# A change to a kernel

A Trainium2 kernel in raw Bass. Each change is traced through the code before it is run; then its result is given, and at the end why.

## The inputs

From the reference program:

~~~python
D_MODEL = 1024
BATCH = 1
SEQ = 1024
DEPTH = 1
GRID_W = 64
CTX_LEN = 256
D_MIX = D_MODEL
D_MLSTM = D_MIX // 2
D_CONV = D_MIX - D_MLSTM
M_HEADS = 4
V_DIM = D_MLSTM // M_HEADS
QK_DIM = V_DIM // 2
D_QK = M_HEADS * QK_DIM
N_GATES = 4 * M_HEADS
CHUNK = 128
CONV_WIDTH = 31
N_EXPERTS = 64
TOP_K = 8
D_EXPERT = D_MODEL // 4
D_SHARED = D_EXPERT
ROUTE_SCALE = 2.5
EXPERT_BLOCK = 128
EPS = 1e-6
IN_SPLITS = (D_QK, 2 * D_QK, 2 * D_QK + D_MLSTM, 2 * D_QK + 2 * D_MLSTM,
             2 * D_QK + 2 * D_MLSTM + N_GATES, 2 * D_QK + 2 * D_MLSTM + N_GATES + D_CONV)
D_IN = 2 * D_QK + 2 * D_MLSTM + N_GATES + 2 * D_CONV
CHUNK_2 = 64
LEFT_CHUNKS = 8
BAND = LEFT_CHUNKS + 1
ATTN_HEADS = 8
HEAD_DIM = 64
D_ATTN = ATTN_HEADS * HEAD_DIM
MAX_REL = 256
REL_FUTURE = CHUNK_2 - 1
N_REL = REL_FUTURE + MAX_REL + 1
D_SSM = D_MODEL // 2
SSM_GROUP = 16
SSM_GROUPS = D_SSM // SSM_GROUP
SSM_STATE = 64
STEP_MIN = 0.001
STEP_MAX = 0.1
N_BRANCH = 2
N_GROUPS = 4
TOP_K_2 = 2
def setup_inputs(seed=0):
    out = dict(first_inputs(seed))
    for name, value in second_inputs(seed + 1).items():
        if name != "x":
            out[name + "_2"] = value
    return out
def setup_inputs(seed=0):
    import zlib
    import numpy as np
    out = dict(_drawn_inputs(seed))
    spreads = {}
    factors = {'conv_ln_b': 2.819,
     'mix_norm_gain_2': 3.657,
     'b_gate_2': 8.0,
     'q_gain_2': 8.0,
     'k_gain_2': 5.985,
     'rel_bias_2': 5.44,
     'ssm_lambda_re_2': 64.0,
     'ssm_log_step_2': 18.887,
     'ssm_b_re_2': 31.728,
     'ssm_b_im_2': 24.624,
     'ssm_c_re_2': 28.848,
     'ssm_c_im_2': 24.952,
     'b_glu_2': 23.275,
     'group_bias_2': 46.705,
     'expert_bias_2': 33.413,
     'ssm_lambda_im_2': 6.289,
     'ffn_norm_gain_2': 4.721}
    for name, (base, spread) in spreads.items():
        noise = np.random.default_rng([zlib.crc32(name.encode()), seed]).standard_normal(out[name].shape)
        drawn = base * np.exp(spread * noise) if base else spread * noise
        out[name] = jnp.asarray(drawn.astype(out[name].dtype))
    for name, factor in factors.items():
        out[name] = (out[name] * factor).astype(out[name].dtype)
    return out
~~~

## The kernel

This version passes the check below. Parts that the changes do not touch are left out, as marked.

~~~python
import math
from contextlib import ExitStack
import concourse.bass as bass
from concourse import mybir
F32 = mybir.dt.float32
F32R = mybir.dt.float32r
I32 = mybir.dt.int32
ACT = mybir.ActivationFunctionType
ALU = mybir.AluOpType
AX_X = mybir.AxisListType.X
P = 128
D = 1024
KD = D // P
T = 1024
# ... lines 15 to 37 left out
        self.sem, self.n = nc.alloc_semaphore(name), 0
    def then(self, ins):
        self.n += 1
        return ins.then_inc(self.sem, 1)
# ... lines 42 to 51 left out
    sb = lambda name, shape, dt=F32: nc.alloc_sbuf_tensor(name, shape, dt)
    s.psum = nc.alloc_psum_tensor("psum", [P, 8 * 512], F32)
    s.bank = [s.psum[:, i * 512:(i + 1) * 512] for i in range(8)]
    s.ident = sb("ident", [P, P])
# ... lines 56 to 64 left out
    s.x_at = -(-nc.sbuf_base // 32) * 32
# ... lines 66 to 81 left out
def sem(s, name):
    s.sems.append(s.nc.alloc_semaphore(name))
    return s.sems[-1]
# ... lines 85 to 203 left out
        self.s, self.at, self.slots, self.part, self.gain_row = s, at, slots, part, gain_row
# ... lines 205 to 207 left out
    def load(self, pool):
        A, s = self.s.A, self.s
        src = A["w_ada"][0].rearrange("(h k p) n -> h p k n", p=P, h=2)
        for h in range(2):
            c0 = (2 + 3 * h) * D
            pool.dma_start(s.gpost[:, h, :], A["b_ada"][0:1, c0:c0 + D].to_broadcast([P, D])).then_inc(self.rows_in, 16)
        n_gain = 0
        for q in range(2 * self.TILES):
            j, kh = divmod(q, 2)
            if q >= 2:
                pool.wait_ge(self.ada_used, q - 1)
            c0 = 2 * D + j * 512
            pool.dma_start(self.slots[q % 2], src[kh][:, :, c0:c0 + 512]).then_inc(self.ada_in[q % 2], 16)
            if kh == 0 and (2 + j // 2) % 3 == 2:
                if n_gain:
                    pool.wait_ge(self.finished, n_gain if n_gain < 3 else self.TILES - 1)
                name = ("g_post_mix", "g_post_ffn")[n_gain // 2]
                pool.dma_start(self.gain_row[:, :], A[name][0:1, (j % 2) * 512:(j % 2) * 512 + 512].to_broadcast([P, 512])).then_inc(self.gain_in, 16)
                n_gain += 1
# ... lines 227 to 232 left out
        to = self.part[:, j % 2, :]
# ... lines 234 to 265 left out
def stage_norm(s, name, src, n_tiles, dst, gain, shift, loaded=None, rows_to=None, sums=None, keep=None):
# ... lines 267 to 273 left out
        normed, turned, moved_a, moved_v = (sem(s, f"{name}_{x}") for x in ("normed", "turned", "moved_a", "moved_v"))
# ... lines 275 to 342 left out
        turned, moved_a, moved_v, kept, src_kept, shift_set = (sem(s, f"{name}_{x}") for x in ("turned", "moved_a", "moved_v", "kept", "src_kept", "shift_set"))
        split = lambda x: x.rearrange("p (q k) -> p k q", k=KD)
        whole = lambda x: x.rearrange("p (k q) -> p k q", k=KD)
# ... lines 346 to 427 left out
    for j, before in reversed(list(enumerate((8, 10, 12, 14, 16, 18, 42, 45)))):
# ... lines 429 to 436 left out
    for kind, _, _ in plan:
        count[kind in by_act] += 1
        place.append(count[kind in by_act])
# ... lines 440 to 442 left out
        w_in = A["w_in"][0].rearrange("(k p) n -> p k n", p=P)
# ... lines 444 to 460 left out
                def load(slot, c0, signal, to=0, n=512):
                    for k in range(0, KD, 4):
                        sp.dma_start(ring[:, slot, k:k + 4, to:to + n], w_in[:, k:k + 4, c0:c0 + n]).then_inc(signal, 16)
# ... lines 464 to 676 left out
    sb = lambda name, shape: s.mixer.enter_context(nc.sbuf_tensor(name, shape, F32))
# ... lines 678 to 694 left out
    s.E, s.EM, s.MX, s.EI, s.EN, s.WS, s.EA = (sb(n, [P, STEPS, 2, H1]) for n in ("E", "EM", "MX", "EI", "EN", "WS", "EA"))
    s.M = sb("M", [P, STEPS + 1, 2, H1])
    s.NMT = sb("NMT", [NCOL, P])
def stage_mlstm(s):
# ... lines 699 to 709 left out
    with nc.sbuf_tensor("neg_mask", [P, 2, P], F32) as neg_mask, \
# ... lines 711 to 720 left out
        with nc.Block() as block:
# ... lines 722 to 790 left out
            def _(act):
# ... lines 792 to 800 left out
                for u, (j, d, h) in enumerate(units):
# ... lines 802 to 804 left out
                    if v >= 0:
# ... lines 806 to 808 left out
                        act.activation(inter[:, v % 2, :], s.bank[2 + v % 2][:, 256:256 + W], ACT.Copy,
                                       scale=s.EI[:, j, d, h:h + 1]).then_inc(inter_ready, 1)
# ... lines 811 to 865 left out
def stage_mix(s):
    nc, A = s.nc, s.A
    N = 512
    with nc.sbuf_tensor("sqh", [P, NT, D_V], F32) as sqh, nc.sbuf_tensor("norm_g", [P, D_V], F32) as norm_g, \
# ... lines 870 to 872 left out
        h_ready, turned, moved_v, moved_a = (sem(s, f"x_{x}") for x in ("h_ready", "turned", "moved_v", "moved_a"))
        mean_done, centred, squared, var_done, y_inv, y_root, y_ready = (sem(s, f"x_{x}") for x in ("mean_done", "centred", "squared", "var_done", "y_inv", "y_root", "y_ready"))
# ... lines 875 to 959 left out
class Post:
    def __init__(self, s, name, y, post, stack, loaded=None, x_back=None):
# ... lines 962 to 964 left out
        self.ss = stack.enter_context(s.nc.sbuf_tensor(f"{name}_pss", [P, NT], F32))
        self.summed, self.inverted, self.rooted, self.scaled, self.x_summed = (
            sem(s, f"{name}_p_{x}") for x in ("summed", "inverted", "rooted", "scaled", "x_summed"))
        self.added = [sem(s, f"{name}_p_added_{x}") for x in ("v", "p")]
    def scalar(self, act, t):
        one = self.ss[:, t:t + 1]
# ... lines 971 to 986 left out
    def vector(self, dve, t):
        one = self.ss[:, t:t + 1]
# ... lines 989 to 999 left out
def stage_out(s, name, src_T, src_low, w_src, post, x_src=None, bias_src=None, src_high=None):
    nc = s.nc
    with ExitStack() as stack:
        sb = lambda n, shape: stack.enter_context(nc.sbuf_tensor(f"{name}_{n}", shape, F32))
        with nc.sbuf_tensor(f"{name}_w_low", [P, KD, D], F32) as w_low:
            pass
        w, w_high = sb("w", [P, KD, D]), sb("w_high", [P, KD, D])
# ... lines 1007 to 1012 left out
        w_in = [sem(s, f"{name}_w_in{i}") for i in range(KD // 2)]
# ... lines 1014 to 1017 left out
        R = lambda ap: ap.bitcast(F32R)
# ... lines 1019 to 1022 left out
        with nc.Block() as block:
            @block.sync
            def _(sp):
                src = w_src.rearrange("(k p) n -> p k n", p=P)
# ... lines 1027 to 1076 left out
            def _(dve):
                for k in range(0, KD, 2):
                    src_part(dve, k)
                    dve.wait_ge(w_cut, k // 2 + 1)
                    dve.tensor_tensor(R(w_low[:, k:k + 2, :]), w[:, k:k + 2, :], w_high[:, k:k + 2, :], ALU.subtract).then_inc(w_ready, 1)
# ... lines 1082 to 1085 left out
                for i in range(2 * NT):
                    t, n = divmod(i, 2)
                    dve.wait_ge(done, i + 1)
                    if inline and n == 0 and t >= SLOTS:
                        dve.wait_ge(inline.added[t % 2], (t - SLOTS) // 2 + 1)
                    cols = slice(n * 512, (n + 1) * 512)
                    other = b[:, cols] if bias_src is not None else s.x[:, t, cols]
                    to = y[:, t % SLOTS, cols] if post is not None else s.x[:, t, cols]
# ... lines 1094 to 1097 left out
                    inline.vector(dve, NT - 1)
class Moe:
    def __init__(self, s, name, E, K, F):
        self.name, self.E, self.K, self.F = name, E, K, F
        self.NB = T * K // P + E
        nc = s.nc
# ... lines 1104 to 1129 stand in the diff
    with nc.sbuf_tensor("w_router", [P, KD, E], F32) as w, nc.sbuf_tensor("b_router", [P, E], F32) as b, \
            nc.sbuf_tensor("score", [P, NT, E], F32) as score, nc.sbuf_tensor("biased", [P, NT, E], F32) as biased, \
            nc.sbuf_tensor("rest", [P, NT, E], F32) as rest, nc.sbuf_tensor("top", [P, NT, 8], F32) as top, \
            nc.sbuf_tensor("wsum", [P, NT], F32) as wsum:
        w_in, logits_done, scored = sem(s, "r_w_in"), sem(s, "r_logits_done"), sem(s, "r_scored")
        with nc.Block() as block:
            @block.sync
            def _(sp):
                sp.dma_start(w[:, :, :], A["w_router"][0].rearrange("(p k) e -> p k e", p=P)).then_inc(w_in, 16)
                sp.dma_start(b[:, :], A["b_router"][0:1, :].to_broadcast([P, E])).then_inc(w_in, 16)
                shared.load(sp)
            @block.tensor
            def _(pe):
                pe.wait_ge(w_in, 32)
# ... lines 1144 to 1149 left out
            def _(act):
                act.wait_ge(logits_done, 1)
                act.activation(score[:, :, :], s.bank[0][:, :].rearrange("p (t e) -> p t e", e=E), ACT.Sigmoid).then_inc(scored, 1)
# ... lines 1153 to 1169 left out
def stage_dispatch(s, mo, gate, mask, start, idx_g, idx_s, row_w, side=None):
    nc = s.nc
    E, K, NB, name = mo.E, mo.K, mo.NB, mo.name
    with nc.sbuf_tensor(f"{name}_key", [P, NT, E], F32) as key, nc.sbuf_tensor(f"{name}_blocks", [P, E], F32) as blocks, \
            nc.sbuf_tensor(f"{name}_before", [P, NT + 1, E], F32) as before, nc.sbuf_tensor(f"{name}_ends", [P, E + 1], F32) as ends, \
            nc.sbuf_tensor(f"{name}_base", [P, E], F32) as base, nc.sbuf_tensor(f"{name}_keys", [P, NT, 8], F32) as keys, \
            nc.sbuf_tensor(f"{name}_dest", [P, NT, K], I32) as dest, nc.sbuf_tensor(f"{name}_pair", [P, NT, K, 3], F32) as pair, \
            nc.sbuf_tensor(f"{name}_hit", [P, E], F32) as hit, nc.sbuf_tensor(f"{name}_tok_i", [P, NT], I32) as tok_i, \
            nc.sbuf_tensor(f"{name}_empty_i", [P, P], I32) as empty_i, nc.sbuf_tensor(f"{name}_empty", [P, P, 3], F32) as empty, \
            nc.sbuf_tensor(f"{name}_back", [P, P, 3], F32) as back:
        ranks_done, keys_ready, empty_ready, table_set = (sem(s, f"{name}_{x}") for x in ("ranks_done", "keys_ready", "empty_ready", "table_set"))
        scattered, read_back, turned, iotas = (sem(s, f"{name}_{x}") for x in ("scattered", "read_back", "tab_turned", "iotas"))
        with nc.Block() as block:
            @block.gpsimd
# ... lines 1184 to 1190 stand in the diff
                    for k in range(K):
                        pool.indirect_dma_start(mo.table, bass.IndirectOffsetOnAxis(ap=dest[:, t, k:k + 1], axis=0),
                                                pair[:, t, k, :], None, bounds_check=NB * P - 1).then_inc(scattered, 16)
            @block.sync
            def _(sp):
                sp.wait_ge(empty_ready, 1)
                sp.dma_start(mo.table.rearrange("(b s) c -> b (s c)", s=P),
                             empty[0:NB, :, :].rearrange("b s c -> b (s c)")).then_inc(table_set, 16)
                for e in range(2):
                    mo.load(sp, e, e)
# ... lines 1201 to 1206 left out
            def _(pe):
                pe.matmul(s.bank[0][:, 0:NT * E], s.tri_le[:, :], mask[:, :, :].rearrange("p t e -> p (t e)"), start=True, stop=True)
                pe.matmul(s.bank[1][:, 0:NT * E], s.ones[:, :], mask[:, :, :].rearrange("p t e -> p (t e)"), start=True, stop=True).then_inc(ranks_done, 1)
# ... lines 1210 to 1212 left out
                for c in range(3):
                    last = pe.transpose(s.bank[2][:, c * P:c * P + NB], back[0:NB, :, c], s.ident[0:NB, 0:NB])
                last.then_inc(turned, 1)
            @block.scalar
            def _(act):
                if side:
                    side.scalar(act)
# ... lines 1220 to 1226 stand in the diff
                    for k in range(K):
                        c.then(dve.tensor_copy(pair[:, :, k, col], tok_i[:, :]))
                c.wait(dve)
                dve.tensor_copy(empty[:, :, 1], empty_i[:, :]).then_inc(empty_ready, 1)
                dve.wait_ge(ranks_done, 1)
                c.then(dve.memset(ends[:, 0:1], 0.0))
                c.then(dve.memset(blocks[:, :], 1.0))
                c.then(dve.memset(before[:, 0, :], 0.0))
                c.link(dve, dve.tensor_copy(before[:, 1:NT + 1, :], s.bank[1][:, 0:NT * E].rearrange("p (t e) -> p t e", t=NT)))
                for t in range(2, NT + 1):
                    c.link(dve, dve.tensor_tensor(before[:, t, :], before[:, t, :], before[:, t - 1, :], ALU.add))
# ... lines 1238 to 1246 left out
                for t in range(NT):
# ... lines 1248 to 1252 left out
                    dve.sem_inc(keys_ready, 1)
                    if side and t in side.AFTER:
                        side.multiply(dve, side.AFTER.index(t))
                if side:
                    side.vector(dve)
# ... lines 1258 to 1266 stand in the diff
    E, F, NB, name = mo.E, mo.F, mo.NB, mo.name
    KF = F // P
    R = lambda ap: ap.bitcast(F32R)
    with ExitStack() as stack:
# ... lines 1271 to 1296 stand in the diff
            with eng.Fori(0, E // 4 - 1) as ep:
                end = None
                for b in range(4):
                    end = one(4 * ep + b, b, ep, False, end)
            end = None
            for b in range(4):
                end = one(E - 4 + b, b, E // 4 - 1, b == 3, end)
# ... lines 1304 to 1315 stand in the diff
                    pool.tensor_copy(ig_now[:, :], idx_g[:, bass.ds(g, 1)]).then_inc(ig_set, 1)
                    pool.wait_ge(ig_set, g + 1)
# ... lines 1318 to 1464 stand in the diff
                        cut(e + 1, (b + 1) % 4)
                    lo = first_block(dve, e) if lo is None else lo
                    hi = first_block(dve, e + 1)
# ... lines 1468 to 1478 stand in the diff
    def __init__(self, s, mo, buffers):
        tensor = lambda n, shape: buffers.enter_context(s.nc.sbuf_tensor(n, shape, F32))
        self.s, self.mo = s, mo
        self.ws, self.wsd = tensor("ws", [P, 2, KD, F1]), tensor("wsd", [P, self.KF, D])
        self.silu, self.hid, self.y = tensor("sh_silu", [P, 2, 512]), tensor("sh_hid", [P, self.KF, T]), tensor("sh_y", [P, self.Y, D])
        self.w_in, self.gu_done, self.silu_ready, self.hid_ready, self.down_done, self.moved = (
            sem(s, f"sh_{x}") for x in ("w_in", "gu_done", "silu_ready", "hid_ready", "down_done", "moved"))
        self.stored = [sem(s, f"sh_stored{i}") for i in range(self.Y)]
    def load(self, sp):
        A = self.s.A
        for i, n in enumerate(("ws_gate", "ws_up")):
            src = A[n][0].rearrange("(p k) f -> p k f", p=P)
            sp.dma_start(self.ws[:, i, :, :], src).then_inc(self.w_in, 16)
        sp.dma_start(self.wsd[:, :, :], A["ws_down"][0].rearrange("(k p) d -> p k d", p=P)).then_inc(self.w_in, 16)
    def store(self, sp):
        for t in range(NT):
            sp.wait_ge(self.moved, 2 * (t + 1))
            sp.dma_start(self.mo.acc[t * P:(t + 1) * P, :], self.y[:, t % self.Y, :]).then_inc(self.stored[t % self.Y], 16)
        for slot in range(self.Y):
            sp.wait_ge(self.stored[slot], 16 * NT // self.Y)
    def tensor(self, pe):
        s, KF = self.s, self.KF
        pe.wait_ge(self.w_in, 48)
# ... lines 1502 to 1510 left out
        for i in range(2 * NT):
# ... lines 1512 to 1519 left out
            last.then_inc(self.down_done, 1)
    def scalar(self, act):
        for i in range(2 * self.KF):
            act.wait_ge(self.gu_done, 2 * i + 1)
# ... lines 1524 to 1526 left out
    def multiply(self, dve, i):
        n, f = divmod(i, self.KF)
        dve.wait_ge(self.gu_done, 2 * i + 2)
# ... lines 1530 to 1532 left out
    def vector(self, dve):
        for i in range(2 * NT):
            t, n = divmod(i, 2)
            dve.wait_ge(self.down_done, i + 1)
# ... lines 1537 to 1539 left out
def ffn1(s):
    nc, A = s.nc, s.A
    mo = Moe(s, "moe1", E1, TOP1, F1)
    gain, shift = (lambda k: s.mod[:, 3, k, 0:1]), (lambda k: s.mod[:, 2, k, 0:1])
    x_kept = nc.dram_tensor("x1_kept", (T, D), F32, kind="Internal").ap()
    stage_norm_rows(s, "norm_f", s.hT, gain, shift, mo.rows, x_kept)
# ... lines 1546 to 1553 stand in the diff
            shared = Shared(s, mo, routing)
            stage_route1(s, mo, gate, mask, shared)
            stage_dispatch(s, mo, gate, mask, start, idx_g, idx_s, row_w, shared)
        stage_experts(s, mo, start, idx_g, idx_s, row_w)
    with ExitStack() as stack:
        acc = stack.enter_context(nc.sbuf_tensor("acc_tok", [P, NT, D], F32))
        acc_in = [sem(s, f"acc1_in{t}") for t in range(NT)]
        x_back = [sem(s, f"x1_back{t}") for t in range(NT)]
        post = Post(s, "post_f", acc, 1, stack, x_back=x_back)
        with nc.Block() as block:
            @block.sync
            def _(sp):
                for t in range(NT):
                    sp.dma_start(acc[:, t, :], mo.acc[t * P:(t + 1) * P, :]).then_inc(acc_in[t], 16)
# ... lines 1568 to 1590 left out
N_REL = FUTURE + MAX_REL + 1
REXT = P - 1 + KEYS
GRP, SG, SP_ = 32, 16, 64
GG = GRP // 2
# ... lines 1595 to 1600 left out
class RelativeBias:
    LO = P - 1 - FUTURE
    def __init__(self, s, stack):
        self.s = s
        self.ext = s.nc.dram_tensor("rel_ext", (H2, REXT + 1), F32, kind="Internal")
        self.tile = stack.enter_context(s.nc.sbuf_tensor("bias2", [P, H2, KEYS], F32))
        self.row = stack.enter_context(s.nc.sbuf_tensor("rext", [H2, REXT + 1], F32))
        self.rel_in, self.ext_ready, self.stored, self.loaded = (sem(s, f"b_{x}") for x in ("rel_in", "ext_ready", "stored", "loaded"))
    def load(self, sp):
        sp.dma_start(self.row[:, self.LO:self.LO + N_REL], self.s.A["rel_bias_2"][0]).then_inc(self.rel_in, 16)
    def spread(self, sp):
# ... lines 1612 to 1614 left out
        src = self.ext.ap()
# ... lines 1616 to 1618 left out
    def extend(self, dve):
        row, lo, hi = self.row, self.LO, self.LO + N_REL
# ... lines 1621 to 1627 left out
class SsmParameters:
    LRE, LIM, STEP, MAG, ANG, SH, CH, AR, AI, FR, FI, T0, T1, T2, M8, NR = range(16)
    def __init__(self, s, stack):
        self.s = s
        sb = lambda name, shape: stack.enter_context(s.nc.sbuf_tensor(name, shape, F32))
# ... lines 1633 to 1660 left out
    def load(self, sp):
        A = self.s.A
        sp.dma_start(self.lam[:, 0, :], A["ssm_lambda_re_2"][0].rearrange("(g two) p -> g (two p)", two=2)).then_inc(self.ins, 16)
        sp.dma_start(self.lam[:, 1, :], A["ssm_lambda_im_2"][0].rearrange("(g two) p -> g (two p)", two=2)).then_inc(self.ins, 16)
        sp.dma_start(self.step2[:, :], A["ssm_log_step_2"][0].rearrange("(g two) -> g two", two=2)).then_inc(self.ins, 16)
        for r, n in enumerate(("ssm_b_re_2", "ssm_b_im_2")):
            sp.dma_start(self.B[:, r, :, :], A[n][0].rearrange("(g two) p c -> (two p) g c", two=2)).then_inc(self.b_in, 16)
        for r, n in enumerate(("ssm_c_re_2", "ssm_c_im_2")):
            src = A[n][0].rearrange("(g two) c p -> g c two p", two=2)
            for g in range(GG):
                q = (g % 8) * SG
                sp.dma_start(self.X[q:q + SG, 2 * r + g // 8, :].rearrange("c (two p) -> c two p", two=2), src[g]).then_inc(self.c_in, 16)
# ... lines 1673 to 1714 left out
        for part in TWO_PI:
# ... lines 1716 to 1752 left out
        for _ in range(3):
# ... lines 1754 to 1760 left out
def stage_qkv(s, qT, kT, v_tok, q_tok, k_tok, bias, ssm):
# ... lines 1762 to 1764 left out
    with nc.sbuf_tensor("w2_ring", [P, 2, KD, 512], F32) as ring, nc.sbuf_tensor("qk_ss", [P, 2, NT * H2], F32) as ss:
        w_ready = [sem(s, f"a_w{i}") for i in range(3)]
        done, copied_v, copied_a, squared, inverted, rooted = (sem(s, f"a_{x}") for x in ("done", "copied_v", "copied_a", "squared", "inverted", "rooted"))
        normed, turned, moved_v, moved_a = (sem(s, f"a_{x}") for x in ("normed", "turned", "moved_v", "moved_a"))
# ... lines 1769 to 1870 left out
        scored, biased, maxed, exped, turned, moved, attended, taken = (sem(s, f"t_{x}") for x in ("scored", "biased", "maxed", "exped", "turned", "moved", "attended", "taken"))
# ... lines 1872 to 1966 left out
        sb = lambda name, shape: ctx.enter_context(nc.sbuf_tensor(name, shape, F32))
# ... lines 1968 to 1983 left out
        sb = lambda name, shape: ctx.enter_context(nc.sbuf_tensor(name, shape, F32))
# ... lines 1985 to 2072 left out
    V, WT, TM, EC, ES, MG, R, SP, dskip = (t[n] for n in ("V", "WT", "TM", "EC", "ES", "MG", "R", "SP", "dskip"))
# ... lines 2074 to 2082 left out
    loc_done, rotated, sp_ready, y_done, y_ready, gelu_ready = (sem(s, f"u_{x}") for x in ("loc_done", "rotated", "sp_ready", "y_done", "y_ready", "gelu_ready"))
# ... lines 2084 to 2204 left out
def ssm2(s, parameters):
    nc = s.nc
    yT = s.x[:, 4:8, :]
    with ExitStack() as ctx:
        sb = lambda name, shape: ctx.enter_context(nc.sbuf_tensor(name, shape, F32))
# ... lines 2210 to 2216 left out
        t["R"] = sb("ssm_R", [P, 2, GG, NCH])
        t["rot"] = sb("ssm_rot", [P, 512])
        stage_ssm(s, t, yT)
def stage_branches(s, yaT, ysT, mT):
    nc, A = s.nc, s.A
    with nc.sbuf_tensor("h_high", [P, KD, T], F32) as h_high, nc.sbuf_tensor("gw_high", [P, 2, KD, 2, P], F32) as w_high, \
            nc.sbuf_tensor("wb_ring", [P, 2, KD, P], F32) as wb, \
            nc.sbuf_tensor("branch_sig", [P, 2, 2, 512], F32) as sig, nc.sbuf_tensor("branch_tmp", [P, 2, 512], F32) as tmp:
        w, w_low = (x[:, 0:4, :].rearrange("p a n -> p (a n)").rearrange("p (q k b c) -> p q k b c", q=2, k=KD, b=2)
# ... lines 2226 to 2231 left out
        R = lambda ap: ap.bitcast(F32R)
        with nc.Block() as block:
# ... lines 2234 to 2243 left out
            def _(pe):
                for i in range(2 * KD):
# ... lines 2246 to 2258 left out
                    for b in range(2):
                        for k in range(KD):
                            if i == 0 and b == 0:
                                pe.wait_ge(h_low_ready, k + 1)
                            high, low = R(w_high[:, m % 2, k, b, :]), R(w_low[:, m % 2, k, b, :])
# ... lines 2264 to 2269 left out
            def _(act):
                def cut(m):
                    act.wait_ge(w_ready[m % 2], 48 * (m // 2 + 1))
                    if m >= 2:
                        act.wait_ge(merged, 2 * (m - 1))
                    act.activation(R(w_high[:, m % 2]), w[:, m % 2], ACT.Copy).then_inc(w_cut, 1)
# ... lines 2276 to 2310 left out
def stage_route2(s, mo, gate, mask):
    nc, A = s.nc, s.A
    NL = NG2 + E2
    with nc.sbuf_tensor("w_r2", [P, KD, NL], F32) as w, nc.sbuf_tensor("b_r2", [P, NL], F32) as b, \
# ... lines 2315 to 2319 left out
        w_in, logits_done, to_exp, exped = (sem(s, f"q_{x}") for x in ("w_in", "logits_done", "to_exp", "exped"))
        one = lambda x, n: x.rearrange("p (t o) -> p t o", o=1).to_broadcast([P, NT, n])
        with nc.Block() as block:
# ... lines 2323 to 2343 left out
            def _(dve):
# ... lines 2345 to 2375 left out
                dve.sem_inc(to_exp, 1)
# ... lines 2377 to 2382 left out
                L(dve.tensor_tensor(gate[:, :, :], gate[:, :, :], one(sums[:, 0, :], E2), ALU.mult))
def ffn2(s):
    nc, A = s.nc, s.A
    mo = Moe(s, "moe2", E2, TOP2, F2)
    v = VEC["ffn_norm_gain_2"]
    gain = lambda k: s.vec[:, v + k:v + k + 1]
    stage_norm_rows(s, "norm_g", s.hT, gain, None, mo.rows, mo.acc)
    out_stored = sem(s, "out_stored")
# ... lines 2391 to 2398 stand in the diff
            stage_dispatch(s, mo, gate, mask, start, idx_g, idx_s, row_w)
        stage_experts(s, mo, start, idx_g, idx_s, row_w)
    with nc.Block() as block:
        @block.sync
        def _(sp):
            sp.dma_start(s.out[0], mo.acc[0:T, :]).then_inc(out_stored, 16)
            sp.wait_ge(out_stored, 16)
def block2(s):
    nc, A = s.nc, s.A
    x_kept = nc.dram_tensor("x2_kept", (T, D), F32, kind="Internal").ap()
# ... lines 2409 to 2451 left out
~~~

## The check

Each version is built for the chip and then run in the instruction-level simulator with its race detector on. The run must end, and the outputs must be finite and agree with the reference within bounds. A version can fail by a data race, a semaphore race, a deadlock, NaN or inf, wrong values, a read of memory that it has not written, or a refusal by the build. The simulator fills memory that was never written with NaN and refuses most reads of bytes that still belong to an earlier tile.

## Change 1, to the kernel above

~~~diff
--- before.py
+++ after.py
@@ -1104,26 +1104,28 @@
         self.rows = nc.dram_tensor(f"{name}_rows", (T, D), F32, kind="Internal").ap()
         self.acc = nc.dram_tensor(f"{name}_acc", (T + P, D), F32, kind="Internal").ap()
         self.table = nc.dram_tensor(f"{name}_table", (self.NB * P, 3), F32, kind="Internal").ap()
-    N_LOAD, RAW, HIGH = 3, 4, 2
+    RAW, HIGH = 4, 2
     GATE, UP, DOWN = slice(0, 2048), slice(2048, 4096), slice(4096, 6144)
     def hold_weights(self, s, buffers, w_gate, w_up, w_down):
         self.buffers = buffers
-        self.raw, self.low = [], []
-        self.w_in = [sem(s, f"{self.name}_w_in{r}") for r in range(self.RAW)]
+        self.raw_at = -(-s.nc.sbuf_base // 32) * 32
+        self.raw = []
+        self.gu_in = [sem(s, f"{self.name}_gu_in{r}") for r in range(self.RAW)]
+        self.dn_in = [sem(s, f"{self.name}_dn_in{r}") for r in range(self.RAW)]
         self.sources = (w_gate, w_up, w_down)
         for r in range(2):
             self.add_slot(s, r)
     def add_slot(self, s, r):
-        with s.nc.sbuf_tensor(f"{self.name}_low{r}", [P, 6144], F32) as low:
-            pass
-        self.low.append(low)
         self.raw.append(self.buffers.enter_context(s.nc.sbuf_tensor(f"{self.name}_raw{r}", [P, 6144], F32)))
+    def load_gate_up(self, sp, e, r):
+        for part, src in zip((self.GATE, self.UP), self.sources):
+            sp.dma_start(self.raw[r][:, part], src[bass.ds(e, 1), :, :].rearrange("o (p k) f -> p (o k f)", p=P)).then_inc(self.gu_in[r], 16)
+    def load_down(self, sp, e, r):
+        sp.dma_start(self.raw[r][:, self.DOWN].rearrange("p (k d) -> p k d", d=D),
+                     self.sources[2][bass.ds(e, 1), :, :].rearrange("o (k p) d -> p (o k) d", p=P)).then_inc(self.dn_in[r], 16)
     def load(self, sp, e, r):
-        w_gate, w_up, w_down = self.sources
-        for part, src in ((self.GATE, w_gate), (self.UP, w_up)):
-            sp.dma_start(self.raw[r][:, part], src[bass.ds(e, 1), :, :].rearrange("o (p k) f -> p (o k f)", p=P)).then_inc(self.w_in[r], 16)
-        sp.dma_start(self.raw[r][:, self.DOWN].rearrange("p (k d) -> p k d", d=D),
-                     w_down[bass.ds(e, 1), :, :].rearrange("o (k p) d -> p (o k) d", p=P)).then_inc(self.w_in[r], 16)
+        self.load_gate_up(sp, e, r)
+        self.load_down(sp, e, r)
 def stage_route1(s, mo, gate, mask, shared):
     nc, A = s.nc, s.A
     E = mo.E
@@ -1184,7 +1186,8 @@
             def _(pool):
                 pool.iota(tok_i[:, :], pattern=[[P, NT]], base=0, channel_multiplier=1).then_inc(iotas, 1)
                 pool.iota(empty_i[:, :], pattern=[[1, P]], base=T, channel_multiplier=0).then_inc(iotas, 1)
-                pool.iota(idx_s[:, 0:1], pattern=[[0, 1]], base=T, channel_multiplier=1).then_inc(iotas, 1)
+                pool.iota(idx_s[:, 0:2], pattern=[[0, 2]], base=T, channel_multiplier=1).then_inc(iotas, 1)
+                pool.iota(idx_s[:, NB + 2:NB + 3], pattern=[[0, 1]], base=T, channel_multiplier=1).then_inc(iotas, 1)
                 pool.wait_ge(table_set, 16)
                 for t in range(NT):
                     pool.wait_ge(keys_ready, t + 1)
@@ -1220,7 +1223,7 @@
             @block.vector
             def _(dve):
                 c = s.dve_c
-                dve.wait_ge(iotas, 3)
+                dve.wait_ge(iotas, 4)
                 c.then(dve.memset(empty[:, :, 0], float(T)))
                 c.then(dve.memset(empty[:, :, 2], 0.0))
                 for col in range(2):
@@ -1258,9 +1261,9 @@
                 dve.wait_ge(turned, 1)
                 c.then(dve.memset(idx_g[:, NB:NB + 2], T))
                 c.then(dve.tensor_copy(idx_g[:, 0:NB], s.bank[2][:, 0:NB]))
-                c.then(dve.tensor_copy(idx_s[:, 1:NB + 1], s.bank[2][:, P:P + NB]))
-                c.then(dve.memset(row_w[:, 0:1], 0.0))
-                c.then(dve.tensor_copy(row_w[:, 1:NB + 1], s.bank[2][:, 2 * P:2 * P + NB]))
+                c.then(dve.tensor_copy(idx_s[:, 2:NB + 2], s.bank[2][:, P:P + NB]))
+                c.then(dve.memset(row_w[:, 0:2], 0.0))
+                c.then(dve.tensor_copy(row_w[:, 2:NB + 2], s.bank[2][:, 2 * P:2 * P + NB]))
                 c.wait(dve)
 def stage_experts(s, mo, start, idx_g, idx_s, row_w):
     nc = s.nc
@@ -1271,26 +1274,27 @@
         sb = lambda n, shape, dt=F32: stack.enter_context(nc.sbuf_tensor(f"{name}_{n}", shape, dt))
         for r in range(2, mo.RAW):
             mo.add_slot(s, r)
-        raw, low, w_in = mo.raw, mo.low, mo.w_in
-        high = [nc.alloc_sbuf_tensor_at(f"{name}_high{h}", [P, 6144], F32, offset=s.x_at + h * 6144 * 4) for h in range(mo.HIGH)]
-        xg, y_blk = sb("xg", [P, D]), sb("y_blk", [P, D])
+        raw, RAW = mo.raw, mo.RAW
+        low = nc.alloc_sbuf_tensor_at(f"{name}_low", [P, RAW * 6144], F32, offset=mo.raw_at)
+        high = nc.alloc_sbuf_tensor_at(f"{name}_high", [P, mo.HIGH * 4096], F32, offset=s.x_at)
+        high_down = nc.alloc_sbuf_tensor_at(f"{name}_high_down", [P, RAW * 2048], F32, offset=s.x_at + mo.HIGH * 4096 * 4)
+        xg, y_blk = sb("xg", [P, D]), sb("y_blk", [P, 2 * D])
         xg_high, xg_low = sb("xg_high", [P, KD, P]), sb("xg_low", [P, KD, P])
         silu, hid = sb("silu", [P, F]), sb("hid", [P, F])
         hid_high, hid_low = sb("hid_high", [P, KF, P]), sb("hid_low", [P, KF, P])
-        ig_now, is_now = sb("ig_now", [P, 1], I32), sb("is_now", [P, 1], I32)
+        ig_now, is_now = sb("ig_now", [P, 1], I32), [sb(f"is_now{q}", [P, 1], I32) for q in range(2)]
         gathered, turned, xh_ready, xl_ready = (sem(s, f"{name}_{x}") for x in ("gathered", "turned", "xh_ready", "xl_ready"))
         gu_done, silu_ready, hid_ready, hid_turned = (sem(s, f"{name}_{x}") for x in ("gu_done", "silu_ready", "hid_ready", "hid_turned"))
-        hh_ready, hl_ready, down_done, y_ready, added = (sem(s, f"{name}_{x}") for x in ("hh_ready", "hl_ready", "down_done", "y_ready", "added"))
+        hh_ready, hl_ready, down_done, y_ready = (sem(s, f"{name}_{x}") for x in ("hh_ready", "hl_ready", "down_done", "y_ready"))
+        added = sem(s, f"{name}_added")
         w_high, w_low = sem(s, f"{name}_w_high"), sem(s, f"{name}_w_low")
-        ig_set, is_set, blank, y_zero, by_zero = (sem(s, f"{name}_{x}") for x in ("ig_set", "is_set", "blank", "y_zero", "by_zero"))
+        ig_set, is_set, blank, y_zero, banks_zero = (sem(s, f"{name}_{x}") for x in ("ig_set", "is_set", "blank", "y_zero", "banks_zero"))
         ig_seen, y_seen, w_seen = (sem(s, f"{name}_{x}") for x in ("ig_seen", "y_seen", "w_seen"))
         HEAD = 1
         bgu, bh, bx = s.bank[0], s.bank[2], s.bank[4:6]
         by = s.bank[6:8]
         both_y = s.psum[:, 6 * 512:8 * 512]
-        gate_up = lambda t, k: t[:, 0:4096].rearrange("p (u k f) -> p u k f", u=2, k=KD)[:, :, k, :]
-        down = lambda t, f, n: t[:, 4096 + f * D + n * 512:4096 + f * D + (n + 1) * 512]
-        PARTS = (mo.GATE, mo.UP, mo.DOWN)
+        of_k = lambda ap, k: ap.rearrange("p (u k f) -> p u k f", u=2, k=KD)[:, :, k, :]
         def first_block(eng, e):
             return eng.value_load(start[0:1, bass.ds(e, 1)], min_val=0, max_val=NB)
         def experts(eng, one):
@@ -1304,12 +1308,15 @@
         with nc.Block() as block:
             @block.sync
             def _(sp):
-                for e in range(2, mo.RAW):
+                for e in range(2, RAW):
                     mo.load(sp, e, e)
                 with sp.Fori(1, E // 4) as ep:
                     for b in range(4):
-                        sp.wait_ge(down_done, first_block(sp, 4 * ep + b - 3) + HEAD)
-                        mo.load(sp, 4 * ep + b, b)
+                        after = first_block(sp, 4 * ep + b - 3)
+                        sp.wait_ge(gu_done, after + HEAD)
+                        mo.load_gate_up(sp, 4 * ep + b, b)
+                        sp.wait_ge(down_done, after + 1 + HEAD)
+                        mo.load_down(sp, 4 * ep + b, b)
             @block.gpsimd
             def _(pool):
                 def gather(g):
@@ -1318,147 +1325,160 @@
                     pool.sem_inc(ig_seen, 1)
                     pool.indirect_dma_start(xg[:, :], None, mo.rows, bass.IndirectOffsetOnAxis(ap=ig_now[:, 0:1], axis=0),
                                             bounds_check=T - 1, oob_is_err=False).then_inc(gathered, 16)
-                def scatter(g):
-                    pool.wait_ge(added, 16 * (g + 1))
-                    pool.tensor_copy(is_now[:, :], idx_s[:, bass.ds(g, 1)]).then_inc(is_set, 1)
-                    pool.wait_ge(is_set, g + 1)
-                    pool.wait_ge(y_ready, g + 1)
+                def scatter(c, q, ready):
+                    pool.tensor_copy(is_now[q][:, :], idx_s[:, bass.ds(c, 1)]).then_inc(is_set, 1)
+                    pool.wait_ge(is_set, c + 1)
+                    pool.wait_ge(y_ready, ready)
+                    pool.wait_ge(added, 16 * (c + 2))
                     pool.sem_inc(y_seen, 1)
-                    pool.indirect_dma_start(mo.acc, bass.IndirectOffsetOnAxis(ap=is_now[:, 0:1], axis=0), y_blk[:, :], None,
+                    pool.indirect_dma_start(mo.acc, bass.IndirectOffsetOnAxis(ap=is_now[q][:, 0:1], axis=0), y_blk[:, q * D:(q + 1) * D], None,
                                             compute_op=ALU.add).then_inc(added, 16)
-                def one(g):
-                    scatter(g)
-                    pool.wait_ge(turned, 2 * (g + 2))
-                    pool.wait_ge(gathered, 16 * (g + 2))
-                    gather(g + 2)
-                def expert(e, b, ep, last, lo):
-                    lo = first_block(pool, e) if lo is None else lo
-                    hi = first_block(pool, e + 1)
-                    with pool.Fori(lo, hi) as g:
-                        one(g)
-                    return hi
                 pool.memset(xg[:, :], 0.0).then_inc(blank, 1)
                 pool.memset(y_blk[:, :], 0.0).then_inc(y_zero, 1)
                 pool.wait_ge(blank, 1)
                 gather(0)
                 pool.wait_ge(y_zero, 1)
-                pool.dma_start(mo.acc[T:T + P, :], y_blk[:, :]).then_inc(added, 16)
+                for i in range(2):
+                    if i:
+                        pool.wait_ge(added, 16)
+                    pool.dma_start(mo.acc[T + 64 * i:T + 64 * i + 64, :], y_blk[0:64, i * D:(i + 1) * D]).then_inc(added, 16)
                 pool.wait_ge(turned, 2)
                 pool.wait_ge(gathered, 16)
                 gather(1)
-                experts(pool, expert)
                 end = first_block(pool, E)
-                scatter(end)
-                pool.wait_ge(gathered, 16 * (end + 2))
-                pool.wait_ge(added, 16 * (end + 2))
+                pairs = end >> 1
+                with pool.Fori(0, pairs) as j:
+                    for q in range(2):
+                        g = 2 * j + q
+                        pool.wait_ge(turned, 2 * (g + 2))
+                        pool.wait_ge(gathered, 16 * (g + 2))
+                        gather(g + 2)
+                        scatter(g, q, g + 1)
+                scatter(2 * pairs, 0, 2 * pairs + 1)
+                scatter(2 * pairs + 1, 1, 2 * pairs + 2)
+                scatter(2 * pairs + 2, 0, end + 2)
+                pool.wait_ge(gathered, 32 * (pairs + 1))
+                pool.wait_ge(added, 16 * (2 * pairs + 5))
             @block.tensor
             def _(pe):
-                for counter in (gu_done, down_done):
+                slot_before = pe.alloc_register(f"{name}_slot_before")
+                for counter in (gu_done, down_done, hid_turned):
                     pe.sem_inc(counter, HEAD)
-                def turn(k):
-                    last = pe.transpose(bx[k // 4][:, (k % 4) * P:(k % 4 + 1) * P], xg[:, k * P:(k + 1) * P], s.ident[:, :])
-                    if k % 4 == 3:
-                        last.then_inc(turned, 1)
-                def one(g, r, h, e):
-                    w_hi, w_lo = high[h], low[r]
+                def turn():
+                    for k in range(KD):
+                        last = pe.transpose(bx[k // 4][:, (k % 4) * P:(k % 4 + 1) * P], xg[:, k * P:(k + 1) * P], s.ident[:, :])
+                        if k % 4 == 3:
+                            last.then_inc(turned, 1)
+                def down(g, r):
+                    pe.wait_ge(y_ready, g + 1)
+                    pe.wait_ge(hh_ready, g + 1)
+                    pe.wait_ge(hl_ready, g + 1)
+                    for f in range(KF):
+                        for n in range(2):
+                            w_hi = R(high_down[:, bass.ds(r * 2048 + (f * D + n * 512), 512)])
+                            w_lo = R(low[:, bass.ds(r * 6144 + (4096 + f * D + n * 512), 512)])
+                            pe.matmul(by[n][:, :], R(hid_high[:, f, :]), w_hi, start=(f == 0), stop=False)
+                            pe.matmul(by[n][:, :], R(hid_high[:, f, :]), w_lo, start=False, stop=False)
+                            last = pe.matmul(by[n][:, :], R(hid_low[:, f, :]), w_hi, start=False, stop=(f == KF - 1))
+                    last.then_inc(down_done, 1)
+                def one(g, b):
+                    w_hi, w_lo = high[:, (b % 2) * 4096:(b % 2 + 1) * 4096], low[:, b * 6144:b * 6144 + 4096]
+                    r = pe.snap(slot_before, min_val=0, max_val=RAW - 1)
                     pe.wait_ge(xh_ready, 2 * (g + 1))
                     pe.wait_ge(xl_ready, 2 * (g + 1))
                     to = bgu.rearrange("p (u f) -> p u f", u=2)
                     for k in range(KD):
                         x_hi, x_lo = R(xg_high[:, k, :]), R(xg_low[:, k, :])
-                        pe.matmul(to, x_hi, R(gate_up(w_hi, k)), start=(k == 0), stop=False)
-                        pe.matmul(to, x_hi, R(gate_up(w_lo, k)), start=False, stop=False)
-                        last = pe.matmul(to, x_lo, R(gate_up(w_hi, k)), start=False, stop=(k == KD - 1))
+                        pe.matmul(to, x_hi, R(of_k(w_hi, k)), start=(k == 0), stop=False)
+                        pe.matmul(to, x_hi, R(of_k(w_lo, k)), start=False, stop=False)
+                        last = pe.matmul(to, x_lo, R(of_k(w_hi, k)), start=False, stop=(k == KD - 1))
                     last.then_inc(gu_done, 1)
                     pe.wait_ge(gathered, 16 * (g + 2))
-                    for k in range(6):
-                        turn(k)
+                    turn()
+                    down(g, r)
                     pe.wait_ge(hid_ready, g + 1)
                     for f in range(KF):
                         last = pe.transpose(bh[:, f * P:(f + 1) * P], hid[:, f * P:(f + 1) * P], s.ident[:, :])
                     last.then_inc(hid_turned, 1)
-                    for k in range(6, KD):
-                        turn(k)
-                    pe.wait_ge(y_ready, g + 1)
-                    pe.wait_ge(w_low, 3 * e + 3)
-                    pe.wait_ge(hh_ready, g + 1)
-                    for f in range(KF):
-                        for n in range(2):
-                            pe.matmul(by[n][:, :], R(hid_high[:, f, :]), R(down(w_hi, f, n)), start=(f == 0), stop=False)
-                            pe.matmul(by[n][:, :], R(hid_high[:, f, :]), R(down(w_lo, f, n)), start=False, stop=False)
-                    pe.wait_ge(hl_ready, g + 1)
-                    for f in range(KF):
-                        for n in range(2):
-                            last = pe.matmul(by[n][:, :], R(hid_low[:, f, :]), R(down(w_hi, f, n)), start=False, stop=(f == KF - 1))
-                    last.then_inc(down_done, 1)
+                    pe.reg_mov(slot_before, b)
                 def expert(e, b, ep, last, lo):
                     lo = first_block(pe, e) if lo is None else lo
                     hi = first_block(pe, e + 1)
-                    pe.wait_ge(w_low, 3 * e + 2)
+                    pe.wait_ge(w_low, 3 * e + 3)
                     pe.sem_inc(w_seen, 1)
                     with pe.Fori(lo, hi) as g:
-                        one(g, b, b % mo.HIGH, e)
+                        one(g, b)
                     return hi
+                pe.reg_mov(slot_before, 0)
                 pe.wait_ge(gathered, 16)
-                for k in range(KD):
-                    turn(k)
+                turn()
                 experts(pe, expert)
+                down(first_block(pe, E), (E - 1) % RAW)
             @block.scalar
             def _(act):
-                def cut(e, r, ep, parts):
-                    act.wait_ge(w_in[r], 16 * mo.N_LOAD * (ep + 1))
-                    for part in parts:
-                        act.activation(R(high[r % mo.HIGH][:, part]), raw[r][:, part], ACT.Copy).then_inc(w_high, 1)
+                def cut(e, r, ep):
+                    act.wait_ge(mo.gu_in[r], 32 * (ep + 1))
+                    for part in (mo.GATE, mo.UP):
+                        at = (r % 2) * 4096 + part.start
+                        act.activation(R(high[:, at:at + 2048]), raw[r][:, part], ACT.Copy).then_inc(w_high, 1)
+                    act.wait_ge(mo.dn_in[r], 16 * (ep + 1))
+                    act.activation(R(high_down[:, r * 2048:(r + 1) * 2048]), raw[r][:, mo.DOWN], ACT.Copy).then_inc(w_high, 1)
                 def take(g, i):
                     act.wait_ge(turned, 2 * g + i + 1)
                     act.activation(R(xg_high[:, 4 * i:4 * i + 4, :]), bx[i].rearrange("p (k n) -> p k n", k=4), ACT.Copy).then_inc(xh_ready, 1)
                 def weigh(g):
                     act.wait_ge(down_done, g + HEAD)
                     act.wait_ge(added, 16 * (g + 1))
-                    act.activation(y_blk[:, :], both_y, ACT.Copy, scale=row_w[:, bass.ds(g, 1)]).then_inc(y_ready, 1)
+                    act.activation(y_blk[:, bass.ds((g & 1) * D, D)], both_y, ACT.Copy, scale=row_w[:, bass.ds(g, 1)]).then_inc(y_ready, 1)
+                def take_hidden(g):
+                    act.wait_ge(hid_turned, g + HEAD)
+                    act.activation(R(hid_high[:, :, :]), bh[:, 0:F].rearrange("p (k n) -> p k n", k=KF), ACT.Copy).then_inc(hh_ready, 1)
                 def one(g):
                     weigh(g)
+                    take_hidden(g)
                     act.wait_ge(gu_done, g + 1 + HEAD)
                     act.activation(silu[:, :], bgu[:, 0:F], ACT.Silu).then_inc(silu_ready, 1)
                     take(g + 1, 0)
-                    act.wait_ge(hid_turned, g + 1)
-                    act.activation(R(hid_high[:, :, :]), bh[:, 0:F].rearrange("p (k n) -> p k n", k=KF), ACT.Copy).then_inc(hh_ready, 1)
                     take(g + 1, 1)
                 def expert(e, b, ep, last, lo):
-                    r, er = (b + 1) % 4, ep + (b == 3)
                     if not last:
-                        cut(e + 1, r, er, PARTS[0:2])
+                        cut(e + 1, (b + 1) % 4, ep + (b == 3))
                     lo = first_block(act, e) if lo is None else lo
-                    if not last:
-                        act.wait_ge(down_done, lo + HEAD)
-                        cut(e + 1, r, er, PARTS[2:3])
                     hi = first_block(act, e + 1)
                     with act.Fori(lo, hi) as g:
                         one(g)
                     return hi
                 s.act_c.link(act, act.activation(silu[:, 0:P], s.ident[:, :], ACT.Silu))
-                cut(0, 0, 0, PARTS)
+                cut(0, 0, 0)
                 take(0, 0)
                 take(0, 1)
-                act.wait_ge(by_zero, 1)
+                act.wait_ge(banks_zero, 2)
+                act.wait_ge(y_zero, 1)
                 experts(act, expert)
-                weigh(first_block(act, E))
+                end = first_block(act, E)
+                weigh(end)
+                take_hidden(end)
+                weigh(end + 1)
             @block.vector
             def _(dve):
                 def cut(e, r):
-                    for i, part in enumerate(PARTS):
+                    for i, part in enumerate((mo.GATE, mo.UP, mo.DOWN)):
+                        at = r * 6144 + part.start
+                        hi = high_down[:, r * 2048:(r + 1) * 2048] if i == 2 else high[:, (r % 2) * 4096 + part.start:(r % 2) * 4096 + part.stop]
                         dve.wait_ge(w_high, 3 * e + i + 1)
-                        dve.tensor_tensor(R(low[r][:, part]), raw[r][:, part], high[r % mo.HIGH][:, part], ALU.subtract).then_inc(w_low, 1)
+                        dve.tensor_tensor(R(low[:, at:at + 2048]), raw[r][:, part], hi, ALU.subtract).then_inc(w_low, 1)
                 def take(g, i):
                     dve.wait_ge(xh_ready, 2 * g + i + 1)
                     k = slice(4 * i, 4 * i + 4)
                     dve.tensor_tensor(R(xg_low[:, k, :]), bx[i].rearrange("p (k n) -> p k n", k=4), xg_high[:, k, :], ALU.subtract).then_inc(xl_ready, 1)
+                def take_hidden(g):
+                    dve.wait_ge(hh_ready, g + 1)
+                    dve.tensor_tensor(R(hid_low[:, :, :]), bh[:, 0:F].rearrange("p (k n) -> p k n", k=KF), hid_high[:, :, :], ALU.subtract).then_inc(hl_ready, 1)
                 def one(g):
+                    take_hidden(g)
                     dve.wait_ge(silu_ready, g + 1)
                     dve.tensor_tensor(hid[:, :], bgu[:, F:2 * F], silu[:, :], ALU.mult).then_inc(hid_ready, 1)
                     take(g + 1, 0)
-                    dve.wait_ge(hh_ready, g + 1)
-                    dve.tensor_tensor(R(hid_low[:, :, :]), bh[:, 0:F].rearrange("p (k n) -> p k n", k=KF), hid_high[:, :, :], ALU.subtract).then_inc(hl_ready, 1)
                     take(g + 1, 1)
                 def expert(e, b, ep, last, lo):
                     if not last:
@@ -1468,11 +1488,13 @@
                     with dve.Fori(lo, hi) as g:
                         one(g)
                     return hi
-                dve.memset(both_y, 0.0).then_inc(by_zero, 1)
+                dve.memset(both_y, 0.0).then_inc(banks_zero, 1)
+                dve.memset(bh, 0.0).then_inc(banks_zero, 1)
                 cut(0, 0)
                 take(0, 0)
                 take(0, 1)
                 experts(dve, expert)
+                take_hidden(first_block(dve, E))
 class Shared:
     KF, Y = F1 // P, 4
     AFTER = (2, 4, 5, 6)
@@ -1546,8 +1568,8 @@
     with ExitStack() as tables:
         tab = lambda name, shape, dt: tables.enter_context(nc.sbuf_tensor(name, shape, dt))
         start = tab("start1", [P, mo.E + 1], I32)
-        idx_g, idx_s = tab("idx_g1", [P, mo.NB + 2], I32), tab("idx_s1", [P, mo.NB + 1], I32)
-        row_w = tab("row_w1", [P, mo.NB + 1], F32)
+        idx_g, idx_s = tab("idx_g1", [P, mo.NB + 2], I32), tab("idx_s1", [P, mo.NB + 3], I32)
+        row_w = tab("row_w1", [P, mo.NB + 2], F32)
         mo.hold_weights(s, tables, A["we_gate"][0], A["we_up"][0], A["we_down"][0])
         with ExitStack() as routing:
             gate, mask = (routing.enter_context(nc.sbuf_tensor(n, [P, NT, mo.E], F32)) for n in ("gate1", "mask1"))
@@ -2391,8 +2413,8 @@
     with ExitStack() as tables:
         tab = lambda name, shape, dt: tables.enter_context(nc.sbuf_tensor(name, shape, dt))
         start = tab("start2", [P, mo.E + 1], I32)
-        idx_g, idx_s = tab("idx_g2", [P, mo.NB + 2], I32), tab("idx_s2", [P, mo.NB + 1], I32)
-        row_w = tab("row_w2", [P, mo.NB + 1], F32)
+        idx_g, idx_s = tab("idx_g2", [P, mo.NB + 2], I32), tab("idx_s2", [P, mo.NB + 3], I32)
+        row_w = tab("row_w2", [P, mo.NB + 2], F32)
         mo.hold_weights(s, tables, A["w_e_gate_2"][0], A["w_e_up_2"][0], A["w_e_down_2"][0])
         with nc.sbuf_tensor("gate2", [P, NT, mo.E], F32) as gate, nc.sbuf_tensor("mask2", [P, NT, mo.E], F32) as mask:
             stage_route2(s, mo, gate, mask)
~~~

### Trace

1. Hunks in order.
- Moe: `w_in` splits into `gu_in` and `dn_in`; `raw_at` is recorded; the per-slot `low` tensors go.
- Dispatch: `idx_s` gets head columns 0:2 and tail column NB+2; `iotas` rises to 4; `idx_s` and `row_w` data shift to column 2.
- Experts buffers: `low` is one alias at `raw_at`; `high` is [P,8192] and `high_down` [P,8192] at `x_at`; `y_blk` doubles; `is_now` becomes two tensors.
- SP: loads are split, waiting on `gu_done` and `down_done`.
- Pool: a pair loop, a new `scatter`, two zeroing DMAs, three tail scatters.
- PE: `down` runs one block late, its slot taken from the register `slot_before`; `hid_turned` gets HEAD.
- ACT and DVE: `cut` is merged, `take_hidden` is added, `bh` is zeroed, tails are added.
- The tables in ffn1 and ffn2 widen.

2. Space and alias. `high` plus `high_down` is 64 KiB from `x_at`, against 48 KiB before. Which tensors lie there (x is [P,8,1024] fp32, 32 KiB; hT likely follows) is in left-out lines. `y_blk` grows by 4 KiB; the total cannot be formed. `low` needs raw0..3 contiguous from `raw_at`. Slots 2 and 3 are added after the routing tensors close, each slot is 24576 bytes, and the other `sb` tensors come later, so the offsets r*6144 match.

3. Register slot. `pe.snap(slot_before, ...)` is taken at the top of each `one`, and `reg_mov(slot_before, b)` comes at the end. For g=0, r=0, and `w_low >= 3` covers slot 0's down part. The final call `down(end, (E-1) % RAW)` uses slot 3, which is right only if the last expert owns a block. `dve.memset(blocks[:, :], 1.0)` and NB = T*K/P + E point to at least one block per expert; the remaining lines are left out.

4. Counting. With HEAD=1, `gu_done` is g+2 after gate/up of block g. `down(g)` handles block g-1 and leaves `down_done` at g+2. `hid_turned` is g+2 after the hid turn of g.
- `weigh(g)` waits `down_done >= g+1`, i.e. `down(g-1)`, block g-2. It scales by `row_w[g]`, which is data column g-2. These agree.
- `weigh(0)` and `weigh(1)` use weight 0 on finite banks: zeroed `both_y`, and `down(0)` on zero hid.
- `down(g)` waits `y_ready >= g+1`, so `weigh(g)` has read banks 6 and 7 before they are overwritten.
- `take_hidden(g)` waits `hid_turned >= g+1`, block g-1. For g=0 it reads `bh` after `banks_zero >= 2`.

5. Bank 2 and hid. The hid turn of g writes `bh` after `down(g)`, which waited `hh_ready` and `hl_ready >= g+1`, so both readers are done. `take_hidden(g+1)` overwrites `hid_high`, which `down(g)` reads. It waits on the hid turn of g, issued after `down(g)`, and the Trainium skill, TensorE page, states that matmuls start and end in program order. DVE's `hid_low` follows through `hh_ready`. DVE writes `hid` for g+1 after `take_hidden(g+1)`, hence after the turn of g. All closed.

6. Banks 4, 5 and 0. `turn()` in `one(g)` overwrites bx after `xh_ready` and `xl_ready >= 2(g+1)`. `take(g+1, 0)` on ACT overwrites `xg_high` after `turned >= 2g+3`, which follows gate/up of g. Gate/up of g+1 overwrites `bgu` after PE's `hid_ready >= g+1`. These hold.

7. Is `high` overwritten while PE reads it? `cut(e+1)` writes half (e+1)%2, last read by the gate/up of expert e-1. ACT has waited `gu_done` for that expert's last block in `one`. DVE's `cut(e-1)` read is covered through PE's `w_low >= 3(e-1)+3`. `high_down` slot (e+1)%4 was read for expert e-3, whose last down is `down(first(e-2))`. The `dn_in` wait follows SP's `down_done >= first(e-2)+2`, which is exactly that down. The old separate `down_done` wait is therefore replaced.

8. SP reloads. Expert n reuses the slot of n-4, with `after = first(n-3)`. The last gate/up of n-4 is block after-1, giving `gu_done` = after+1, matching `after + HEAD`. Its down is `down(after)`, giving after+2, also matching. Deadlock? ACT's `cut(n)` runs before the blocks of n-1. By then it has run `weigh(first(n-3))` and `take_hidden`, provided expert n-3 has a block, so `down(after)` can finish. With step 3's one-block minimum there is no cycle.

9. DMA semaphores with two in flight. The Trainium skill, DMA page, warns that a shared semaphore can be filled by a later DMA's partial counts. `gu_in` is waited at the full 32 and `dn_in` at 16 per round. On `added`, the second zeroing DMA waits 16, `scatter(0)` waits 32, and `scatter(c)` waits 16(c+2), meaning two zeroings plus c scatters. One DMA is in flight at a time, which also serialises the accumulates into `acc`.

10. `y_blk` halves. `weigh(g)` writes half g&1 after `added >= 16(g+1)`, i.e. two zeroings plus scatters 0..g-2. `scatter(g-2)` was the half's last reader. For g=0, the wait on 16 covers zeroing DMA 0, which reads half 0. For g=1, the wait on 32 covers DMA 1, which reads half 1. `act.wait_ge(y_zero, 1)` orders the memset. `scatter(c)` waits `y_ready >= c+1`.

11. `is_now[q]`. The copy in `scatter(c)` now comes before the `added` wait. Its previous reader is `scatter(c-2)`. `scatter(c-1)` waited `added >= 16(c+1)`, which includes c-2, earlier on Pool. Closed. `ig_now` is guarded by `gathered >= 16(g+2)`.

12. Tail. ACT weighs 0..end+1, so `y_ready` ends at end+2.
- end even, 2p=end: scatters end and end+1 wait end+1 and end+2. Scatter end+2 resends half 0 using `idx_s[end+2]`, which is block `end`, an empty block with dump rows T+s, or column NB+2 when end=NB, written by the new iota. It is finite and lands in dump rows.
- end odd, 2p=end-1: scatters end-1, end and end+1 run, the last with half (end+1)&1=0 and `y_ready >= end+2`.
- Final counts: 2+2p+3 DMAs give 16(2p+5); 2p+2 gathers give 32(p+1).

13. Gathers against PE. `one(g)` needs gather g+1, and the last block needs gather `end`. The loop issues up to 2p+1, which is end+1 (even) or end (odd). The loop's `turned >= 2(g+2)` at g=2p-1 needs `one(2p-1)`, which exists. In steady state gather(g+2) waits for the turn in `one(g)`, `scatter(g)` waits for `weigh(g)`, and `weigh(g)` needs `scatter(g-2)`. The chain is acyclic. Dynamic indices stay in bounds: `idx_s` up to NB+2 of NB+3, `row_w` up to end+1 ≤ NB+1, `idx_g` up to NB+1.

14. Operands. PE reads the moving operand at a register offset, and ACT has both a dynamic output and a dynamic scale. The Trainium skill does not say whether the builder accepts these. The DVE memset of PSUM is fp32, a legal dtype. Dynamic reads of `low` and `high_down` touch only slot r, ordered in steps 7 and 8.

15. Weighing. No printed line gives a fault. The riskiest new access is the late `down(g, r)` reading `low` and `high_down` against the reload and recut of that slot, closed by `sp.wait_ge(down_done, after + 1 + HEAD)`. The remaining risk lies in the dynamic operands, the snapped register and the 64 KiB at `x_at`. The forecast is a pass.

Verdict before the run: it passes the check (chance of passing: 62 in 100).

### Result

The version passed the check. It also gave the right result on a Trainium2 chip.

## Why change 1 passed

A near version failed with a data race:

~~~text
RaceCondition: Single-core race (core 0)
READ(moe1_acc) without proper synchronization with prior op WRITE(moe1_acc) that updates moe1_added0 to 32, but this READ only waited on moe1_added0 >= 16 since its last clear or decrement (1 increments before that are not counted). Both are SDMA packets (numbered per (queue, engine) ring, over the whole run, in the order their producers registered them): prior is packet #90 on SWDGE queue 0 (qPoolDynamic) engine 0; current is packet #92 on SWDGE queue 0 (qPoolDynamic) engine 0: same ring (engine 0), but no packet from #90 up to (not including) #92 carries DMB, and a bit on the later packet it [cut]
[cut]
~~~

From that version to this one (the hunks that bear on the fault; 2 others are left out):

~~~diff
--- before.py
+++ after.py
@@ -1287,5 +1287,5 @@
         gu_done, silu_ready, hid_ready, hid_turned = (sem(s, f"{name}_{x}") for x in ("gu_done", "silu_ready", "hid_ready", "hid_turned"))
         hh_ready, hl_ready, down_done, y_ready = (sem(s, f"{name}_{x}") for x in ("hh_ready", "hl_ready", "down_done", "y_ready"))
-        added = [sem(s, f"{name}_added{q}") for q in range(2)]
+        added = sem(s, f"{name}_added")
         w_high, w_low = sem(s, f"{name}_w_high"), sem(s, f"{name}_w_low")
         ig_set, is_set, blank, y_zero, banks_zero = (sem(s, f"{name}_{x}") for x in ("ig_set", "is_set", "blank", "y_zero", "banks_zero"))
@@ -1326,19 +1326,21 @@
                     pool.indirect_dma_start(xg[:, :], None, mo.rows, bass.IndirectOffsetOnAxis(ap=ig_now[:, 0:1], axis=0),
                                             bounds_check=T - 1, oob_is_err=False).then_inc(gathered, 16)
-                def scatter(c, q, before, ready):
-                    pool.wait_ge(added[q], 16 * (before + 1 + q))
+                def scatter(c, q, ready):
                     pool.tensor_copy(is_now[q][:, :], idx_s[:, bass.ds(c, 1)]).then_inc(is_set, 1)
                     pool.wait_ge(is_set, c + 1)
                     pool.wait_ge(y_ready, ready)
+                    pool.wait_ge(added, 16 * (c + 2))
                     pool.sem_inc(y_seen, 1)
                     pool.indirect_dma_start(mo.acc, bass.IndirectOffsetOnAxis(ap=is_now[q][:, 0:1], axis=0), y_blk[:, q * D:(q + 1) * D], None,
-                                            compute_op=ALU.add).then_inc(added[q], 16)
+                                            compute_op=ALU.add).then_inc(added, 16)
                 pool.memset(xg[:, :], 0.0).then_inc(blank, 1)
-                pool.memset(y_blk[:, 0:D], 0.0).then_inc(y_zero, 1)
+                pool.memset(y_blk[:, :], 0.0).then_inc(y_zero, 1)
                 pool.wait_ge(blank, 1)
                 gather(0)
                 pool.wait_ge(y_zero, 1)
-                pool.dma_start(mo.acc[T:T + P, :], y_blk[:, 0:D]).then_inc(added[0], 16)
-                pool.sem_inc(added[1], 32)
+                for i in range(2):
+                    if i:
+                        pool.wait_ge(added, 16)
+                    pool.dma_start(mo.acc[T + 64 * i:T + 64 * i + 64, :], y_blk[0:64, i * D:(i + 1) * D]).then_inc(added, 16)
                 pool.wait_ge(turned, 2)
                 pool.wait_ge(gathered, 16)
~~~

The weak spot is the accumulate into `mo.acc`. With `y_blk` and `is_now` doubled, two scatters could be in flight together. The Trainium skill, DMA page, gives the rule: an accumulating DMA reads its destination and writes it later, a write landing in between is lost, even from the same ring, so it must wait for the earlier DMA's semaphore.

The line that holds is `pool.wait_ge(added, 16 * (c + 2))`: two zeroing DMAs plus scatters 0..c-1, all landed before scatter c issues. The code before the change had the same chain in `pool.wait_ge(added, 16 * (g + 1))`.

The near version split `added` by half, with `pool.wait_ge(added[q], 16 * (before + 1 + q))`. That orders scatter c after scatter c-2 only, enough for the buffers, not for `acc`. The message names a READ that waited `added0 >= 16` against a WRITE taking `added0` to 32. Scatter 0 takes `added[0]` from 16 to 32. Scatter 1 waits `added[1] >= 32`, already met by `pool.sem_inc(added[1], 32)`, and never waits for 32 on `added[0]`. The pair is likely these two. Both index with the dump rows T+p of `idx_s[:, 0:2]`. Later neighbours can share a token row across experts, where a lost addition would reach the output on a chip (not run).

The trace in hindsight. The forecast was right. Step 9 decided it: `added` keeps one DMA in flight, "which also serialises the accumulates into `acc`". Step 15 ranked the late `down(g, r)` as riskiest; the near run failed on the accumulates instead. Step 10's "`scatter(c)` waits `y_ready >= c+1`" is too broad: when `end` is even, the last tail scatter, c = end+2, waits only for `end + 2`, which is c, as step 12 works out.

Step 2 left the 64 KiB at `x_at` to left-out lines and assumed slots 2 and 3 land right after slot 1. Step 3 guessed one block per expert from `memset(blocks[:, :], 1.0)`; steps 7, 8 and the final `down` rest on that guess. Step 14 left the dynamic operands open. The build, simulator pass and chip run settle these, and the snapped `slot_before`, for these inputs.

To carry over. To keep: when a change double-buffers the source of accumulating DMAs that can share rows of one destination, check that each accumulate is ordered after the full count of the one directly before it; waiting only on the semaphore of its own buffer half guards the buffer but leaves neighbouring accumulates unordered.
